# A change to a kernel

A Trainium2 kernel in Tile. Each change is traced through the code before it is run; then its result is given, and at the end why.

## The inputs

From the reference program:

~~~python
D_MODEL = 2048
BATCH = 1
SEQ = 512
DEPTH = 1
CHUNK = 64
HEAD_DIM = 128
N_HEADS_SB = 8
N_HEADS_FOX = 8
W_SB = N_HEADS_SB * HEAD_DIM
W_FOX = N_HEADS_FOX * HEAD_DIM
MIX_WIDTH = W_SB + W_FOX
IN_COLS = 3 * W_SB + 3 * W_FOX + N_HEADS_FOX
D_FF = 4 * D_MODEL
Q_BLOCK = 128
EPS = 1e-6
kernel_name = "hybrid_stickbreaking_fox_block"
_drawn_inputs = setup_inputs
def setup_inputs(seed: int = 0) -> dict:
    key = jax.random.key(seed)
    ks = jax.random.split(key, 12)
    f32 = jnp.float32
    x = jax.random.normal(ks[0], (BATCH, SEQ, D_MODEL), f32)
    g_attn = 1.0 + 0.05 * jax.random.normal(ks[1], (DEPTH, D_MODEL), f32)
    w_in = jax.random.normal(ks[2], (DEPTH, D_MODEL, IN_COLS), f32) * D_MODEL ** -0.5
    b_f = jax.random.uniform(ks[3], (DEPTH, N_HEADS_FOX), f32, 1.0, 4.0)
    g_out_sb = 1.0 + 0.05 * jax.random.normal(ks[4], (DEPTH, W_SB), f32)
    g_out_fox = 1.0 + 0.05 * jax.random.normal(ks[5], (DEPTH, W_FOX), f32)
    w_out = jax.random.normal(ks[6], (DEPTH, MIX_WIDTH, D_MODEL), f32) * MIX_WIDTH ** -0.5
    g_mlp = 1.0 + 0.05 * jax.random.normal(ks[7], (DEPTH, D_MODEL), f32)
    w_up = jax.random.normal(ks[8], (DEPTH, D_MODEL, D_FF), f32) * D_MODEL ** -0.5
    w_down = jax.random.normal(ks[9], (DEPTH, D_FF, D_MODEL), f32) * D_FF ** -0.5
    g_final = 1.0 + 0.05 * jax.random.normal(ks[10], (D_MODEL,), f32)
    return {"x": x, "g_attn": g_attn, "w_in": w_in, "b_f": b_f,
            "g_out_sb": g_out_sb, "g_out_fox": g_out_fox, "w_out": w_out,
            "g_mlp": g_mlp, "w_up": w_up, "w_down": w_down, "g_final": g_final}
def setup_inputs(seed=0):
    import zlib
    import numpy as np
    out = dict(_drawn_inputs(seed))
    spreads = {}
    factors = {}
    for name, (base, spread) in spreads.items():
        noise = np.random.default_rng([zlib.crc32(name.encode()), seed]).standard_normal(out[name].shape)
        drawn = base * np.exp(spread * noise) if base else spread * noise
        out[name] = __import__('jax').numpy.asarray(drawn.astype(out[name].dtype))
    for name, factor in factors.items():
        out[name] = (out[name] * factor).astype(out[name].dtype)
    return out
~~~

## The kernel

This version passes the check below. Parts that the changes do not touch are left out, as marked.

~~~python
from contextlib import ExitStack
import concourse.bass as bass
import concourse.tile as tile
from concourse import mybir
from concourse._compat import with_exitstack
from concourse.masks import make_identity
F32 = mybir.dt.float32
F32R = mybir.dt.float32r
AF = mybir.ActivationFunctionType
ALU = mybir.AluOpType
PSUM = bass.MemoryType.PSUM
P = 128
NT = 512
TB = NT // P
D = 2048
KC = D // P
NH = 8
DFF = 4 * D
EPS = 1e-6
SCALE = P ** -0.5
NEG = -1.0e30
WSB = NH * P
O1 = 6 * WSB
NU = DFF // P // 2
NV = 3 * P
# ... lines 26 to 28 left out
def block_kernel(ctx, tc, x, g_attn, w_in, b_f, g_out_sb, g_out_fox, w_out, g_mlp, w_up, w_down, g_final, y):
# ... lines 30 to 34 left out
    cp = ctx.enter_context(tc.tile_pool(name="const", bufs=1))
    wp = ctx.enter_context(tc.tile_pool(name="w", bufs=3))
    gates = cp.tile([P, TB, NH], F32, name="gates")
    cp.tile([P, 64], F32, name="pad0")
# ... lines 39 to 42 left out
    def split(hi, lo, src, scale=None):
        if scale is None:
            ins = act.copy(hi, src)
            lows[0] = dve.tensor_tensor(lo, src, hi.bitcast(F32), op=ALU.subtract)
        else:
            ins = act.mul(hi, src, scale)
            lows[0] = dve.scalar_tensor_tensor(lo, src, scale, hi.bitcast(F32), op0=ALU.mult, op1=ALU.subtract)
        return ins
    more_parts, turn = [], [0]
    def hi_lo(n):
# ... lines 53 to 56 left out
        return [wp.tile([P, 2 * NT], F32R, tag=f"w{c}", name=f"w{c}")[:, :n] for c in "hl"]
# ... lines 58 to 61 left out
    def rsqrt(out, v, a, b):
        act.activation(a, v, AF.Ln)
        act.activation(a, a, AF.Exp, scale=-0.5)
        dve.scalar_tensor_tensor(b, a, -0.5, v, op0=ALU.mult, op1=ALU.mult)
        dve.tensor_tensor(b, b, a, op=ALU.mult)
        dve.scalar_tensor_tensor(out, b, 1.5, a, op0=ALU.add, op1=ALU.mult)
    def row_rstd(ss, name):
        v = cp.tile([P, TB], F32, name=name + "v")
        dve.tensor_reduce(v, ss, axis=mybir.AxisListType.X, op=ALU.add)
        dve.tensor_scalar(v, v, 1.0 / D, EPS, op0=ALU.mult, op1=ALU.add)
        a = cp.tile([P, TB], F32, name=name + "a")
        b = cp.tile([P, TB], F32, name=name + "b")
        rsqrt(v, v, a, b)
        return v
    def u_tile(c):
        return tuple(up.tile([P, NT], F32R, tag=f"u{p}{c}", name=f"u{p}") for p in "hl")
    ident = cp.tile([P, P], F32, name="ident")
    make_identity(nc, ident)
    g_rows = cp.tile([KC, P], F32, name="g_rows")
    act.dma_start(g_rows, g_attn[0].rearrange("(h p) -> h p", p=P))
    act.preload_act_table_set("natural_log_exp_and_others")
    g_in = cp.tile([P, KC], F32, name="g_in")
    g_rest = cp.tile([P, KC + 2 * NH], F32, name="g_rest")
    g_up, g_sb, g_fx = g_rest[:, :KC], g_rest[:, KC:KC + NH], g_rest[:, KC + NH:]
    bf = cp.tile([P, NH], F32, name="bf")
    eps = cp.tile([P, 1], F32, name="eps")
    pool.memset(eps, EPS)
    cp.tile([P, 8], F32, name="pad1")
    sums = cp.tile([P, TB, 4], F32, name="ss1")
    ss1, last_sum, before_last = sums[:, :, :2], sums[:, 0, 2:3], sums[:, 1, 2:3]
    ss2 = cp.tile([P, TB, 4], F32, name="ss2")
    ss3 = cp.tile([P, TB, 4], F32, name="ss3")
# ... lines 94 to 102 left out
    h4 = [[form1.tile([P, 4, NT], F32R, tag=EARLY[2 * i + j], name=f"h{c}{i}") for j, c in enumerate("HL")] for i in range(KC // 4)]
    hH, hL = ([h4[k // 4][c][:, k % 4, :] for k in range(KC)] for c in range(2))
# ... lines 105 to 107 left out
    K8 = KC // 2
    def v_columns(h):
        return 2 * WSB + h * P if h < NH else o0 + 2 * WSB + (h - NH) * P
    class Plan:
        def __init__(self):
            self.jobs = []
        def at(self, t, f, *args):
            self.jobs.append((t, len(self.jobs), f, args))
        def run(self):
            for _, _, f, args in sorted(self.jobs, key=lambda j: j[:2]):
                f(*args)
    class Piece:
        def __init__(self, src, a, b):
            self.src, self.a, self.b = src, a, b
        def load(self):
            self.raw = wp.tile([P, self.a, self.b], F32, tag="wraw", name="wraw")
            sp.dma_start(self.raw, self.src)
        def source(self):
            return self.raw
        def cast(self):
            self.hi, self.lo = (w.rearrange("p (a b) -> p a b", a=self.a) for w in hi_lo(self.a * self.b))
            act.copy(self.hi, self.source())
        def low(self):
            lows[0] = dve.tensor_tensor(self.lo, self.source(), self.hi.bitcast(F32), op=ALU.subtract)
        def plan(self, plan, load, cast, low):
            plan.at(load, self.load)
            plan.at(cast, self.cast)
            plan.at(low, self.low)
            return self
    def q_piece(i, which, half):
        h = order[i]
        c0 = (o0 if h >= NH else 0) + h % NH * P + which * WSB
        return Piece(w_in[half * K8 * P:(half + 1) * K8 * P, c0:c0 + P].rearrange("(a p) c -> p a c", p=P), K8, P)
# ... lines 141 to 143 left out
    with ExitStack() as stage:
        vf = stage.enter_context(tc.tile_pool(name="vf", bufs=1, reuse_waits="tile"))
        vq = [stage.enter_context(tc.tile_pool(name="vq0", bufs=1, side="right", reuse_waits="tile"))]
        vps = [stage.enter_context(tc.tile_pool(name=f"v{c}", bufs=1, space=PSUM, reuse_waits="tile")) for c in "xyz"]
        trp = stage.enter_context(tc.tile_pool(name="tr0", bufs=2, space=PSUM, reuse_waits="tile"))
        HALVES = slice(0, 4), slice(4, 8)
        x1 = vf.tile([P, 2, K8, 2 * P], F32, tag="e0", name="x1")
        x11, x21 = x1[:, 0], x1[:, 1]
        x12, f5 = (vf.tile([P, K8, 2 * P], F32, tag=f"e{i}", name=name) for i, name in ((1, "x12"), (2, "f5")))
        def bank(c):
            return vps["xyz".index(c)].tile([P, 2, NT], F32, tag=c, name=f"v{c}")
        def vtile(i):
            return vq[min(i, 1)].tile([P, K8, NV], F32, tag=f"q{i}", name=f"q{i}")
        def stored(i):
            return vq[0].tile([P, 2, NV], F32, tag=f"s{i}", name=f"s{i}")
# ... lines 159 to 162 left out
        plan = Plan()
# ... lines 164 to 166 left out
        def load_x(k, n):
# ... lines 168 to 174 left out
        def turn_x(k):
# ... lines 176 to 178 left out
        def x_high(k):
            act.mul(hH[k], turned[k], g_in[:, k:k + 1])
        def x_low(k):
            dve.scalar_tensor_tensor(hL[k], turned[k], g_in[:, k:k + 1], hH[k].bitcast(F32), op0=ALU.mult, op1=ALU.subtract)
        def x_more(k):
            act.mul(x1[:, :, k, :], turned[k].rearrange("p (s n) -> p s n", s=2), g_in[:, k:k + 1])
        def x_sum(k):
            g, a = g_in[:, k:k + 1], k - K8
            dve.scalar_tensor_tensor(f5[:, a, :], turned[k][:, 2 * P:], g, x21[:, a, :], op0=ALU.mult, op1=ALU.add)
            dve.tensor_scalar(x12[:, a, :], turned[k][:, :2 * P], g, None, op0=ALU.mult)
        def square_x(half, t):
            x_ = xt[half][:, :, t, :]
            act.activation(x_, x_, AF.Square, accum_out=ss1[:, t, half:half + 1])
        Y, Z = bank("y"), bank("z")
        first_ps = [Y[:, 0], Y[:, 1], Z[:, 0], Z[:, 1]]
# ... lines 194 to 228 stand in the diff
            s, j = int(name[0]) - 1, int(name[1]) - 1
            c0 = v_columns(order[2 if group == 1 else 8]) + j * NV
            for a in range(0, K8, 2):
                sp.dma_start(t_[:, a:a + 2], vrows[s][:, a:a + 2, c0:c0 + NV])
        plan.at(mm_at[6], load_quadrant, 1, "21", 0)
        TV = mm_at[KC - 1] + step - 0.2
        rows_ = xr.tile([KC + 2 * NH, P], F32, name="rows")
        def load_rows():
            i = 0
            for r in (g[0].rearrange("(h p) -> h p", p=P) for g in (g_mlp, g_out_sb, g_out_fox)):
                act.dma_start(rows_[i:i + r.shape[0], :], r)
                i += r.shape[0]
            act.dma_start(bf, b_f.to_broadcast([P, NH]))
# ... lines 242 to 256 stand in the diff
            if i == 0:
                first_v[0] = wp.tile([P, TB, 2 * P], F32, tag="wraw", name="v0")
            act.copy(first_v[0][:, 2 * i:2 * i + 2], ps[:, :, :2 * P])
# ... lines 260 to 267 stand in the diff
                self.a, self.b, self.first = 2, NV, first
                self.names = {1: ("11",), 2: ("21",), 3: ("22",), 5: ("11", "12", "11"), 6: ("11", "22", "11"),
                              4: ("21", "21", "11"), 7: ("12", "22", "12")}[p]
            def source(self):
                return quads[self.group][self.names[0]][:, self.a0:self.a0 + 2]
            def sum(self):
                out, u, v = (quads[self.group][n][:, self.a0:self.a0 + 4] for n in self.names)
                dve.tensor_tensor(out, u, v, op=ALU.subtract)
            def left(self, k):
                p = self.p
                if p in (1, 2, 4):
                    i, j = {1: (0, 0), 2: (1, 0), 4: (1, 1)}[p]
                    return [h[k + i * K8][:, j * 2 * P:(j + 1) * 2 * P] for h in (hH, hL)]
                return [h[:, k, :] for h in S[p]]
            def multiply(self):
                ps = self.T[0]
                for t in range(2):
                    ts = slice(t * P, (t + 1) * P)
                    for i in range(2):
                        k = self.a0 + i
                        lh, ll = self.left(k)
                        mm3(ps[:, t, :NV], lh[:, ts], ll[:, ts], self.hi[:, i, :], self.lo[:, i, :],
                            self.first and k == 0, k == K8 - 1)
# ... lines 291 to 297 stand in the diff
                w = Product(p, group, a, T, new is not None)
# ... lines 299 to 331 stand in the diff
            for i in range(2):
                act.mul(out[:, i, :], T[0][:, i, :NV], r1s[0][:, t0 + i:t0 + i + 1])
        def added(name, T, t0, group, j):
            out = keep[name]
            for i in range(2):
# ... lines 337 to 349 stand in the diff
            xr_cm.__exit__(None, None, None)
            vq.append(stage.enter_context(tc.tile_pool(name="vq1", bufs=1, side="right", reuse_waits="tile")))
            for name, i in (("11", 1), ("12", 2), ("22", 3)):
                load_quadrant(1, name, i)
        plan.at(TV + 3.6, open_quads)
        for group in (1, 2):
# ... lines 356 to 365 stand in the diff
            plan.at(t + 4 * TP + 0.6, saved, "12", lambda: stored(0), T["y"], 0)
            product(4, group, X4, t + 4 * TP, "x")
            product(7, group, T["y"], t + 5 * TP)
            plan.at(t + 6 * TP + 0.5, added, "22", T["y"], 2, group, 1)
            plan.at(t + 6 * TP + 0.5, saved, "21", third, T["y"], 2)
            plan.at(t + 6 * TP + 1.9, added, "21", X4, 2, group, 0)
# ... lines 372 to 381 stand in the diff
                plan.at(t + 7 * TP - 1.0, load_quadrant, 2, "22", 3)
        first_piece.plan(plan, TV + 13 * TP, TV + 14 * TP - 3.5, TV + 14 * TP - 1.5)
        plan.run()
    acc_cms = [tc.tile_pool(name=f"acc{c}", bufs=2, space=PSUM, reuse_waits="tile") for c in "ab"]
    accs = [cm.__enter__() for cm in acc_cms]
    acc_turn = [0]
    class acc:
        @staticmethod
        def tile(*args, **kwargs):
            acc_turn[0] += 1
            return accs[1 - acc_turn[0] % 2].tile(*args, **kwargs)
# ... lines 393 to 397 left out
    with tc.tile_pool(name="att", bufs=1, side="right", reuse_waits="tile") as at, \
            tc.tile_pool(name="attp", bufs=1, space=PSUM, reuse_waits="tile") as atp:
# ... lines 400 to 408 left out
        r1, fl = r1s[0], gates
        u_of, v_of, ps_of, now = {}, {}, {}, {}
        plan = Plan()
# ... lines 412 to 416 left out
        def widen_r1():
            w = now["rw"] = at.tile([P, NT], F32, tag="uh4", name="rw")
            for t in range(TB):
                dve.tensor_copy(w[:, t * P:(t + 1) * P], r1[:, t:t + 1].to_broadcast([P, P]))
# ... lines 421 to 424 left out
        def gates_1():
            for t in range(TB):
                dve.scalar_tensor_tensor(fl[:, t, :], fl[:, t, :], r1[:, t:t + 1], bf, op0=ALU.mult, op1=ALU.add)
            dve.tensor_copy(utri, tri)
            dve.tensor_copy(onesr, one)
        def gates_2():
            act.activation(fe, fl, AF.Abs)
            act.activation(fe, fe, AF.Exp, scale=-1.0)
            act.activation(fe, fe, AF.Ln, bias=1.0)
            dve.scalar_tensor_tensor(fl, fl, 0.0, fe, op0=ALU.min, op1=ALU.subtract)
# ... lines 435 to 441 left out
        def gates_4():
            act.copy(cq, now["cps"][:, :, :NH])
            dve.tensor_tensor(cq, cq, now["cps"][:, :, NH:], op=ALU.add)
# ... lines 445 to 452 left out
        def project(i, which, piece, half, k0, k1):
            if half == 0 and k0 == 0:
                ps_of[i, which] = acc.tile([P, NT], F32, tag="acc", name="accq")
            for a in range(k0, k1):
                k = half * K8 + a
                mm3(ps_of[i, which], piece.hi[:, a, :], piece.lo[:, a, :], hH[k], hL[k], k == 0, k == KC - 1)
        def scale_u(i, which):
            f = now["qf"] = at.tile([P, NT], F32, tag="uh4", name="qf")
            ps = ps_of.pop((i, which))
            if which:
                dve.tensor_tensor(f, ps, rb, op=ALU.mult)
            else:
                dve.scalar_tensor_tensor(f, ps, SCALE, rb, op0=ALU.mult, op1=ALU.mult)
# ... lines 466 to 468 left out
        def low_u(i, which):
            hi, lo = u_of[i, which]
            dve.tensor_tensor(lo, now["qf"], hi.bitcast(F32), op=ALU.subtract)
        def v_tiles():
            return tuple(at.tile([P, TB, 2 * P], F32R, tag=f"v{c}", name=f"v{c}", bufs=2) for c in "hl")
        def load_v(n):
            group, i = [(0, 0), (1, 0), (1, 1), (1, 2), (2, 0), (2, 1), (2, 2)][n]
            now["vr"] = at.tile([P, TB, 2 * P], F32, tag="vr", name="vr")
            sp.dma_start(now["vr"], vd[group][:, :, i * 2 * P:(i + 1) * 2 * P])
        def high_v(n):
            v_of[n] = v_tiles()
            if n == 0:
                for t in range(TB):
                    act.mul(v_of[n][0][:, t], now["vr"][:, t], r1[:, t:t + 1])
            else:
                act.copy(v_of[n][0], now["vr"])
        def low_v(n):
            vh, vl = v_of[n]
            if n == 0:
                for t in range(TB):
                    dve.scalar_tensor_tensor(vl[:, t], now["vr"][:, t], r1[:, t:t + 1], vh[:, t].bitcast(F32), op0=ALU.mult, op1=ALU.subtract)
            else:
                dve.tensor_tensor(vl, now["vr"], vh.bitcast(F32), op=ALU.subtract)
# ... lines 492 to 497 left out
        class Head:
# ... lines 499 to 508 left out
            def plan_sb(self, plan, t):
# ... lines 510 to 513 left out
                def soft():
                    act.activation(self.w, self.w, AF.Exp, scale=-1.0)
                    act.activation(self.w, self.w, AF.Ln, bias=1.0)
                def maxed():
                    dve.scalar_tensor_tensor(self.w, self.s, 0.0, self.w, op0=ALU.max, op1=ALU.add)
                    causal(self.w, ALU.is_gt, 0.0)
                def scan():
                    for r in rows(self.w):
                        dve.tensor_tensor_scan(r[:, ::-1], r[:, ::-1], r[:, ::-1], 0.0, op0=ALU.add, op1=ALU.max)
                    dve.tensor_tensor(self.w, self.s, self.w, op=ALU.subtract)
                def weights():
                    act.activation(self.w, self.w, AF.Exp)
# ... lines 526 to 528 left out
            def plan_fox(self, plan, t):
                h = self.h - NH
                def load():
                    self.cb = at.tile([P, NT], F32, tag="ul5", name="cb")
                    sp.dma_start(self.cb, ckd[h:h + 1, :].to_broadcast([P, NT]))
                def start():
                    w = self.w = wide("w")
                    for i, r in enumerate(rows(self.s)):
                        dve.scalar_tensor_tensor(rows(w)[i], r, cq[:, i, h:h + 1], self.cb[:, :(i + 1) * P], op0=ALU.add, op1=ALU.add)
                    causal(w, ALU.is_ge, NEG)
                def maxed():
                    ml = at.tile([P, P], F32, tag="ml", name="ml")
                    self.mx, self.l = ml[:, :TB], ml[:, 16:16 + TB]
                    for i, r in enumerate(rows(self.w)):
                        dve.tensor_reduce(self.mx[:, i:i + 1], r, axis=mybir.AxisListType.X, op=ALU.max)
                    dve.tensor_scalar(self.mx, self.mx, -1.0, None, op0=ALU.mult)
                def soft():
                    for i, r in enumerate(rows(self.w)):
                        act.activation(r, r, AF.Exp, bias=self.mx[:, i:i + 1], accum_out=self.l[:, i:i + 1])
                def scale():
                    dve.reciprocal(self.l, self.l)
                    for i, r in enumerate(rows(self.w)):
                        dve.tensor_scalar(r, r, self.l[:, i:i + 1], None, op0=ALU.mult)
                for dt, f in ((-4.0, load), (10.85, start), (14.6, maxed), (16.8, soft), (20.1, scale)):
# ... lines 553 to 567 left out
            def p_low(self):
                dve.tensor_tensor(self.pl, self.pt[:, :1280], self.ph.bitcast(F32), op=ALU.subtract)
            def product(self):
                v, hs = v_of[self.i // 2], slice(self.i % 2 * P, (self.i % 2 + 1) * P)
                if self.i == 2 * NH - 1:
                    oq = atp.tile([P, 1536], F32, tag="s", name="oq")
                    self.o, self.q = oq[:, :NT], oq[:, NT:2 * NT]
                else:
                    self.o, self.q = atp.tile([P, NT], F32, tag="o", name="o"), None
                for j in range(TB):
                    n = NT - j * P
                    js = slice(OFF_T[j], OFF_T[j] + n)
                    last_heads[0] = mm3(self.o[:, j * P:], v[0][:, j, hs], v[1][:, j, hs], self.ph[:, js], self.pl[:, js], j == 0, j == TB - 1)
# ... lines 581 to 596 left out
            def square_low(self):
                dve.tensor_tensor(self.sl, self.sq, self.sh.bitcast(F32), op=ALU.subtract)
# ... lines 599 to 603 left out
            def norm_1(self):
                act.activation(self.ra, self.q, AF.Ln, scale=1.0 / P, bias=eps)
                act.activation(self.ra, self.ra, AF.Exp, scale=-0.5)
            def norm_2(self):
                gv = g_sb[:, self.h:self.h + 1] if self.h < NH else g_fx[:, self.h - NH:self.h - NH + 1]
                sq, va, ra = self.sq, self.va, self.ra
                dve.scalar_tensor_tensor(sq, self.q, P * EPS, ra, op0=ALU.add, op1=ALU.mult)
                dve.tensor_tensor(sq, sq, ra, op=ALU.mult)
                dve.scalar_tensor_tensor(va, sq, -3.0 * P, ra, op0=ALU.add, op1=ALU.mult)
                dve.scalar_tensor_tensor(mixed[:, self.h, :], self.os, gv, va, op0=ALU.mult, op1=ALU.mult)
        class WeightSums:
            def __init__(self, m, ds, place):
                self.m, self.ds, self.place, self.n = m, ds, place, len(ds) * NT
            def load(self, sides=(0, 1)):
                if 0 in sides:
                    self.b = self.place()
                    self.q = [self.b[:, i] for i in range(4)]
                for s in sides:
                    src = w_out[(2 * self.m + s) * P:(2 * self.m + s + 1) * P].rearrange("p (j c) -> p j c", j=2)
                    sp.dma_start(self.b[:, 2 * s:2 * s + 2], src[:, :, self.ds[0] * NT:self.ds[0] * NT + self.n])
            def high(self, i):
                self.both = at.tile([P, 2, NT], F32R, tag="thi", name="tboth")
                act.copy(self.both[:, 0], self.q[(0, 2)[i]][:, :NT])
            def low(self, i):
                dve.tensor_tensor(self.both[:, 1], self.q[(0, 2)[i]][:, :NT], self.both[:, 0].bitcast(F32), op=ALU.subtract)
                sp.dma_start(wraws[i][:, self.m // 2, :, self.m % 2], self.both.bitcast(F32))
            def sum(self, i):
                out, u, v = ((0, 1, 0), (1, 3, 1), (3, 3, 0), (2, 2, 3))[i]
                dve.tensor_tensor(self.q[out], self.q[u], self.q[v], op=ALU.subtract)
            def high_6(self):
                self.hi = at.tile([P, 2, NT], F32R, tag="thi", name="thi")[:, 0]
                act.copy(self.hi, self.q[3][:, :NT])
            def low_6(self):
                t2 = self.q[3][:, :NT]
                dve.tensor_tensor(t2.bitcast(F32R), t2, self.hi.bitcast(F32), op=ALU.subtract)
                sp.dma_start(whigh[:, self.m // 2, self.m % 2], self.hi.bitcast(F32))
            def store(self, q0=0, q1=4):
                sp.dma_start(wsums[:, self.m // 2, q0:q1, self.ds[0]:self.ds[0] + len(self.ds), self.m % 2],
# ... lines 642 to 662 stand in the diff
            if step == 0 and t == 0:
                banks = [accs[1].tile([P, NT], F32, tag="acc", name="accv") for _ in range(2)]
                now["v"] = [banks[t_ // 2][:, t_ % 2 * 2 * P:(t_ % 2 + 1) * 2 * P] for t_ in range(TB)]
            ts = slice(t * P, (t + 1) * P)
            for i in range(4):
                k = 4 * step + i
                mm3(now["v"][t], hH[k][:, ts], hL[k][:, ts], pieces[step].hi[:, i, :], pieces[step].lo[:, i, :],
                    k == 0 and t % 2 == 0, k == KC - 1)
        def take_last_values():
            vh, vl = v_of[NH - 1] = v_tiles()
            for t in range(TB):
                split(vh[:, t, :], vl[:, t, :], now["v"][t], r1[:, t:t + 1])
            last_heads[2] = lows[0]
        TRI, TPER = 0.681, 27.05
        heads = [Head(i) for i in range(2 * NH)]
        T0 = 0.0
        begin_ = [T0 - 21.8] + [T0 + 0.0 + TPER * n for n in range(2 * NH)]
        for n in range(2 * NH + 1):
            t = TPER * n
            i_s, i_o = n - 1, n - 2
            if n < 2 * NH:
                pieces = []
                for a, (which, hf) in enumerate(((0, 0), (0, 1), (1, 0), (1, 1))):
                    if n + a == 0:
                        pieces.append(first_piece)
                        continue
                    cast, low = ((-11.7, -6.9), (0.3, 5.4), (5.6, 10.9), (12.45, 13.95))[a]
                    if n == 1 and a == 0:
                        cast, low = -7.0, -5.0
                    if n == 0:
                        cast, low = ((0, 0), (0.3, 1.5), (3.0, 5.0), (10.9, 13.0))[a]
                    pieces.append(q_piece(n, which, hf).plan(plan, t + cast - 16, t + cast, t + low))
# ... lines 695 to 697 left out
                for a, k0, k1, dt in marks:
                    plan.at(t + dt, project, n, (0, 0, 1, 1)[a], pieces[a], a % 2, k0, k1)
                for which, dt in ((0, 21.4), (1, TPER + 0.3)):
# ... lines 701 to 703 left out
            else:
                pieces = []
                for a in range(4):
                    c = v_columns(order[2 * NH - 2])
                    k0 = 4 * a
                    w = Piece(w_in[k0 * P:(k0 + 4) * P, c:c + 2 * P].rearrange("(a p) c -> p a c", p=P), 4, 2 * P)
                    cast, low = ((-11.7, -6.9), (0.3, 3.3), (9.0, 10.0), (13.0, 14.5))[a]
                    pieces.append(w.plan(plan, t + cast - 16, t + cast, t + low))
                unit = 0
                for a in range(4):
                    for tt in range(TB):
                        dt = 1.45 * unit + (0 if unit < 2 else 1.95) + (0 if unit < 13 else 1.1)
                        plan.at(t + dt, last_values, pieces, a, tt)
# ... lines 717 to 719 left out
            if 0 <= i_s < 2 * NH:
                H = heads[i_s]
                ts = t + 6.45 if n < 2 * NH else t + 2.95
                plan.at(ts, H.scores)
                (H.plan_sb if H.h < NH else H.plan_fox)(plan, ts - 6.45)
                tp = t + 23.3 if n < 2 * NH else t + 2.9 + 1.95 + 1.45 * 11 - 0.05
                plan.at(tp, H.turn)
                plan.at(tp + 1.2, H.p_high)
# ... lines 728 to 736 stand in the diff
                plan.at(t + 2.7, H.square)
                plan.at(t + 4.6, H.square_low)
                plan.at(t + 6.0, H.norm_sums)
                plan.at(t + 6.55, H.norm_1)
                plan.at(t + 7.95, H.norm_2)
        for i, dt in ((2 * NH - 2, 1.0), (2 * NH - 1, 3.0)):
            H = heads[i]
            plan.at(t_end + dt, H.product)
            plan.at(t_end + dt + 2.0, H.square)
            plan.at(t_end + dt + 3.7, H.square_low)
            plan.at(t_end + dt + 4.5, H.norm_sums)
            plan.at(t_end + dt + 5.0, H.norm_1)
            plan.at(t_end + dt + 6.3, H.norm_2)
        for dt, f in ((5.4, widen_r1), (6.0, turn_r1), (6.7, lambda: act.copy(rb, now["rb"])), (6.8, gates_1), (8.0, gates_2), (10.8, gates_3),
# ... lines 751 to 759 stand in the diff
    for cm in acc_cms[::-1]:
        cm.__exit__(None, None, None)
    form2 = ctx.enter_context(tc.tile_pool(name="form2", bufs=1, reuse_waits="tile"))
    class form:
        @staticmethod
        def tile(*args, tag, **kwargs):
            return (form1 if tag in EARLY else form2).tile(*args, tag=tag, **kwargs)
    G_ORDER = (1, 2, 6, 5, 7, 3, 4)
    G = {p: [form.tile([P, NH, 2 * P], F32R, tag=ROOMS[2 * i + c], name=f"g{p}") for c in range(2)]
         for i, p in enumerate(G_ORDER)}
    F = {p: [None, None] for p in A_ORDER}
    def f_parts(p, a):
        t_ = F[p][a // 2 % 2]
        return [t_[:, a // 4 * 2 + a % 2, c, :] for c in range(2)]
# ... lines 774 to 782 left out
    def a_source(p, c, s=None):
        a11, a21, a12, a22 = (c[:, :, i, j:j + 2 * P] for i in range(2) for j in (0, 2 * P))
        s = a22 if s is None else s
        if p == 5:
            dve.tensor_tensor(s, a21, a22, op=ALU.add)
        if p == 6:
            dve.tensor_tensor(s, s, a11, op=ALU.subtract)
        if p == 7:
            dve.tensor_tensor(a21, a11, a21, op=ALU.subtract)
        if p == 3:
            dve.tensor_tensor(a12, a12, s, op=ALU.subtract)
# ... lines 794 to 796 left out
    class Unit:
        def __init__(self, u):
# ... lines 799 to 803 left out
            if u >= 2:
                self.load(0)
                self.load(1)
            self.A = None
            self.both = u >= 2
        def load(self, i, a=slice(0, KC // 2)):
            if a.start == 0:
                self.raw = rw.tile([P, KC // 2, 2 * P], F32, tag="rw", name="wu")
                self.b.append([self.raw[:, :, j * P:(j + 1) * P] for j in range(2)])
            sp.dma_start(self.raw[:, a], self.rows[i][:, a])
        def source(self, p):
            (b11, b12), (b21, b22) = self.b
            if p == 5:
                dve.tensor_tensor(b11, b12, b11, op=ALU.subtract)
            if p == 6:
                dve.tensor_tensor(b11, b22, b11, op=ALU.subtract)
            if p == 4:
                dve.tensor_tensor(b21, b21, b11, op=ALU.subtract)
            if p == 7:
                dve.tensor_tensor(b12, b22, b12, op=ALU.subtract)
# ... lines 824 to 851 left out
        def product(self, p):
            ins = self.multiply(p, self.parts(p))
            self.finish(p)
            return ins
        def copies(self, p):
# ... lines 857 to 867 left out
            at_ = {6: (1, t1), 2: (0, t1), 7: (1, t2), 4: (0, t2)}.get(p)
            if at_ is not None:
                ps = self.B if p == 2 else self.A
                act.copy(self.c[:, at_[0], at_[1]], ps[:, :2 * P])
                act.copy(self.m6 if p == 6 else self.l[:, at_[0], at_[1]], ps[:, 2 * P:])
        def sums(self, p):
            t1, t2 = slice(0, 2 * P), slice(2 * P, NT)
            if p == 7:
                for q, ps in ((self.c, self.C[:, :2 * P]), (self.l, self.C[:, 2 * P:])):
                    dve.tensor_tensor(q[:, 1, t2], q[:, 1, t2], ps, op=ALU.add)
            if p == 3:
                dve.tensor_tensor(self.c[:, 1, t1], self.c[:, 1, t1], self.C[:, :2 * P], op=ALU.add)
                dve.tensor_tensor(self.l[:, 1, t1], self.m6, self.C[:, 2 * P:], op=ALU.add)
                dve.tensor_tensor(self.c, self.c, self.l, op=ALU.add)
# ... lines 882 to 885 left out
        def finish(self, p):
# ... lines 887 to 906 left out
            if p == 7:
                dve.tensor_tensor(self.c[:, 1, t2], self.m, self.C, op=ALU.add)
            if p == 2:
                dve.tensor_tensor(self.c[:, 0, t1], self.m1, self.B, op=ALU.add)
            if p == 4:
                act.copy(self.c[:, 0, t2], self.A)
            if p == 3:
                dve.tensor_tensor(self.c[:, 1, t1], self.m6, self.C, op=ALU.add)
# ... lines 915 to 917 left out
    A, B, C = (q.tile([P, 2, NT], F32, name=f"acco{c}") for c, q in zip("abc", (aps, bps, cps)))
# ... lines 919 to 924 left out
    def parts_at(pool_, tag):
        t_ = pool_.tile([P, 2, 2 * NT], F32R, tag=tag, name="wx")
        return [t_[:, 0], t_[:, 1]]
    px_cm = tc.tile_pool(name="px", bufs=1, reuse_waits="tile")
    px = px_cm.__enter__()
    def out_piece(p, db, m0):
        hi, lo = (w.rearrange("p (a b) -> p a b", a=2) for w in hi_lo(2 * NT))
        if db == 0 and p in (1, 2):
            begun_ = [sp.dma_start(w.bitcast(F32), wraws[p - 1][:, m0 // 2, i]) for i, w in enumerate((hi, lo))][1]
        elif db == 0 and p == 6:
# ... lines 935 to 947 left out
    def out_weights(p, db, m0):
        raw = wp.tile([P, 2, NT], F32, tag="wraw", name="wo")
# ... lines 950 to 957 left out
    first_loads = [(u, k, slice(a, a + 2)) for u in range(2) for k in range(2) for a in range(0, KC // 2, 2)]
    hr, quarter = [[None, None], [None, None]], {}
    def begin(t, j, db):
        if t + j + db == 0:
            quarter[t, j] = wp.tile([P, 2, NT], F32, tag="wraw", name="x2")
# ... lines 963 to 965 left out
    def take(p, db):
        q, ps = {1: ((0, 0), A[db]), 5: ((1, 1), C), 6: ((0, 1), A[db]), 2: ((0, 0), B[db]), 7: ((1, 1), A[db]),
                 3: ((0, 1), C), 4: ((1, 0), A[db])}[p]
        for t in range(2) if p == 4 else [slice(0, 2)]:
            dve.tensor_tensor(quarter[q][:, t, :], quarter[q][:, t, :], ps[:, t, :], op=ALU.add)
# ... lines 971 to 986 left out
    def take_squares():
        t0, n, x_ = squares.pop(0)
# ... lines 989 to 995 left out
    for db in range(2):
# ... lines 997 to 1020 left out
        for i, p in enumerate(G_ORDER):
# ... lines 1022 to 1036 left out
            if db == 0 and p == 5:
# ... lines 1038 to 1040 left out
                rw = ctx.enter_context(tc.tile_pool(name="rw", bufs=5, side="right", reuse_waits="tile"))
# ... lines 1042 to 1083 left out
        st = wp.tile([P, 2, 2, 2 * P], F32R, tag="wraw", name="st")
# ... lines 1085 to 1095 left out
        st = wp.tile([P, 2, NT], F32R, tag="wraw", name="su")
# ... lines 1097 to 1110 left out
    def load_b(group, db):
# ... lines 1112 to 1114 left out
        for s in range(2):
            for j in range(2):
                t_ = rw.tile([P, n, NT], F32, tag="rw", name="wd")
                c0 = j * 2 * NT + db * NT
# ... lines 1119 to 1158 left out
    def add_residual(p, db):
        t0, j = {2: (0, 0), 3: (0, 1), 4: (1, 0), 7: (1, 1)}[p]
        r = wp.tile([P, 2, NT], F32, tag="wraw", name="xr")
# ... lines 1162 to 1194 left out
    dve.tensor_reduce(v2, ss2, axis=mybir.AxisListType.X, op=ALU.add)
    dve.tensor_scalar(v2, v2, 1.0 / D, EPS, op0=ALU.mult, op1=ALU.add)
    ev = cp.tile([P, TB], F32, name="ev")
    dve.scalar_tensor_tensor(ev, v2, EPS, v2, op0=ALU.mult, op1=ALU.mult)
# ... lines 1199 to 1228 left out
        if w is not None and k not in srcs and k not in rooms:
# ... lines 1230 to 1232 left out
        if w is not None and k not in rooms:
# ... lines 1234 to 1237 left out
        if w is not None and k in srcs:
# ... lines 1239 to 1241 left out
    def form_low():
# ... lines 1243 to 1293 left out
    M1.append(mps2.tile([P, 2, NT], F32, tag="m1", name="m1_1"))
# ... lines 1295 to 1299 left out
    def last_weights(n, at_):
# ... lines 1301 to 1303 left out
        for u in range(2):
            t_ = at_[u]([P, 2, 2, NT], f"ws{n}_{u}")
# ... lines 1306 to 1309 left out
    def last_hidden(u, *tiles):
        us[u] = []
        for i in range(2):
            t_ = tiles[i]([P, 2, NT], f"us{u}_{i}")
# ... lines 1314 to 1316 left out
    pieces = [(p, db) for db in range(2) for p in (2, 3, 7, 4)]
# ... lines 1318 to 1372 left out
    in_w = lambda shape, name: wp.tile(shape, F32R, tag="wraw", name=name)
# ... lines 1374 to 1411 left out
        v, a, b_ = (cp.tile([P, 1], F32, name=f"{c}3{t}") for c in "vab")
# ... lines 1413 to 1418 left out
        act.activation(a, a, AF.Exp, scale=-0.5)
# ... lines 1420 to 1480 left out
def kernel(**inputs):
# ... lines 1482 to 1487 left out
    arrays, args = {}, []
    for name in _INS:
        a = _np.ascontiguousarray(inputs[name])
        arrays[f"in_{name}_dram"] = a
        args.append(nc.dram_tensor(f"in_{name}_dram", a.shape, _mybir.dt.from_np(a.dtype), kind="ExternalInput").ap())
    for i, (shape, dtype) in enumerate(_OUTS):
        dt = _mybir.dt.from_np(_np.dtype(dtype))
        args.append(nc.dram_tensor(f"out_{i}_dram", shape, dt, kind="ExternalOutput").ap())
# ... lines 1496 to 1500 left out
~~~

## The check

Each version is built for the chip and then run in the instruction-level simulator with its race detector on. The run must end, and the outputs must be finite and agree with the reference within bounds. A version can fail by a data race, a semaphore race, a deadlock, NaN or inf, wrong values, a read of memory that it has not written, or a refusal by the build. The simulator fills memory that was never written with NaN and refuses most reads of bytes that still belong to an earlier tile. Tile gives a tile its slot at its first write; tiles of one tag take their slots in the order in which the code first writes them, while other ready work may be reordered; a deadlock over slots is found when the kernel is built.

## Change 1, to the kernel above

~~~diff
--- before.py
+++ after.py
@@ -194,35 +194,48 @@
         w_rows = w_in.rearrange("(s a p) c -> a p s c", s=2, p=P)
         c0, m = v_columns(order[0]), 2 * P + NH
         w_of = {}
-        def first_values(j, piece, i):
-            for t in range(TB):
+        def first_values(j, piece, i, half):
+            for t in (2 * half, 2 * half + 1):
                 ts = slice(t * P, (t + 1) * P)
                 mm3(first_ps[t][:, :m], hH[j][:, ts], hL[j][:, ts], piece.hi[:, i, :], piece.lo[:, i, :], j == 0, j == KC - 1)
         seq = [j for k in range(K8) for j in (k, k + K8)]
-        t0, step = 6.5, 1.95
+        t0, step = 6.5, 1.93
         mm_at = {j: t0 + step * n for n, j in enumerate(seq)}
         LOADS = {0: 1, 1: 1, 2: 2, 4: 4}
-        for n, j in enumerate(seq):
+        pieces = {}
+        for j in (0, K8):
+            pieces[j] = Piece(w_rows[0][:, j // K8:j // K8 + 1, c0:c0 + m], 1, m), 0
+        for k in range(1, K8):
+            w = Piece(w_rows[k][:, :, c0:c0 + m], 2, m)
+            pieces[k], pieces[k + K8] = (w, 0), (w, 1)
+        begin = [(load_x, 0, 1), (pieces[0][0].load,), (load_x, 8, 1), (pieces[8][0].load,), (load_x, 1, 1), (load_x, 9, 1),
+                 (pieces[1][0].load,), (load_x, 2, 2), (load_x, 10, 2), (pieces[2][0].load,), (pieces[3][0].load,),
+                 (load_x, 4, 4), (load_x, 12, 4)]
+        for i, (f, *args) in enumerate(begin):
+            plan.at(-50 + i, f, *args)
+        for j in seq:
             k, t = j % K8, mm_at[j]
-            if k in LOADS:
-                plan.at(-50 + k + j / KC, load_x, j, LOADS[k])
-            plan.at(t - 3.0, turn_x, j)
-            plan.at(t - 2.5, x_high, j)
-            plan.at(t - 1.7, x_low, j)
+            plan.at(t - 2.95 if j else -1.0, turn_x, j)
+            plan.at(t - 2.2, x_high, j)
+            plan.at(t - 1.45, x_low, j)
             if j < K8:
-                plan.at(t - 1.8, x_more, j)
+                plan.at(t - 1.5, x_more, j)
             else:
-                plan.at(t - 0.9, x_sum, j)
+                plan.at(t - 0.7, x_sum, j)
+            w, i = pieces[j]
             if k == 0:
-                piece = Piece(w_rows[0][:, j // K8:j // K8 + 1, c0:c0 + m], 1, m).plan(plan, -50 + k + j / KC, t - 2.2, t - 1.0)
-                plan.at(t, first_values, j, piece, 0)
+                plan.at(t - 2.1, w.cast)
+                plan.at(t - 1.3, w.low)
             elif j < K8:
-                piece = Piece(w_rows[k][:, :, c0:c0 + m], 2, m).plan(plan, -50 + k + 0.6 if k in LOADS else t - 9, t - 1.1, t - 0.95)
-                plan.at(t, first_values, j, piece, 0)
-                plan.at(t + step, first_values, j + K8, piece, 1)
+                if k > 3:
+                    plan.at(t - 13, w.load)
+                plan.at(t - 3.2, w.cast)
+                plan.at(t - 2.6, w.low)
+            for half in range(2):
+                plan.at(t + 0.74 * half, first_values, j, w, i, half)
         plan.at(-60, columns, g_in, g_rows, KC)
         for t in range(TB):
-            plan.at(mm_at[3] + 2 * step * (t + 1) + 0.3, square_x, 0, t)
+            plan.at(mm_at[4 + t] - 0.8, square_x, 0, t)
         quads = {1: {}, 2: {}}
         def load_quadrant(group, name, i):
             t_ = quads[group][name] = vtile(i)
@@ -242,15 +255,16 @@
         def take_rows():
             columns(g_rest, rows_, KC + 2 * NH)
             dve.tensor_scalar(g_rest[:, KC:], g_rest[:, KC:], -0.5 / P, None, op0=ALU.mult)
-        plan.at(mm_at[4], load_rows)
-        plan.at(TV - 0.1, take_rows)
+        plan.at(mm_at[3] - 0.8, load_rows)
+        plan.at(TV + 0.6, take_rows)
         def sums_of_x(p, a):
             out, u, v = {7: (x21, x11, x21), 6: (x11, f5, x11)}[p]
             dve.tensor_tensor(out[:, a], u[:, a], v[:, a], op=ALU.subtract)
-        plan.at(mm_at[5] + 1.0, sums_of_x, 7, HALVES[0])
-        plan.at(mm_at[6] + 1.0, sums_of_x, 6, HALVES[0])
+        plan.at(mm_at[5] - 0.7, sums_of_x, 7, HALVES[0])
+        plan.at(mm_at[6] - 0.7, sums_of_x, 6, HALVES[0])
+        plan.at(mm_at[7] - 0.6, sums_of_x, 7, HALVES[1])
         for t in range(TB):
-            plan.at(TV + 0.2 + t, square_x, 1, t)
+            plan.at(TV - 2.4 + (0, 1.8, 3.6, 5.6)[t], square_x, 1, t)
         S = {}
         first_v = [None]
         def copy_first(i, ps):
@@ -260,8 +274,8 @@
             act.copy(gates[:, 2 * i:2 * i + 2], ps[:, :, 2 * P:m])
             if i == 1:
                 sp.dma_start(vd[0], first_v[0])
-        plan.at(TV + 1.0, copy_first, 0, Y)
-        plan.at(TV + 4.0, copy_first, 1, Z)
+        plan.at(TV + 4.3, copy_first, 0, Y)
+        plan.at(TV + 6.5, copy_first, 1, Z)
         class Product(Piece):
             def __init__(self, p, group, a, T, first):
                 self.p, self.a0, self.T, self.group = p, a, T, group
@@ -291,7 +305,7 @@
         def new_bank(T, c):
             T[0] = bank(c)
         TP = 8.45
-        def product(p, group, T, t, new=None, leads=(6.9, 4.3, 2.4)):
+        def product(p, group, T, t, new=None, leads=(6.4, 4.2, 2.6)):
             if new is not None:
                 plan.at(t - 0.01, new_bank, T, new)
             for n, a in enumerate(range(0, K8, 2)):
@@ -299,33 +313,33 @@
                 tm = t + TP / 4 * n
                 if len(w.names) > 1 and a % 4 == 0:
                     plan.at(tm - leads[0], w.sum)
-                plan.at(tm - leads[1], w.cast)
-                plan.at(tm - leads[2], w.low)
+                if group == 1 and p == 2:
+                    plan.at(t + (-3.3, -1.5, 0.3, 2.3)[n], w.cast)
+                    plan.at(t + (-1.5, -0.3, 2.2, 4.0)[n], w.low)
+                elif group == 1 and p == 1:
+                    plan.at(t + (-3.35, -1.25, 0.85, 2.95)[n], w.cast)
+                    plan.at(t + (-2.45, -0.15, 1.95, 4.15)[n], w.low)
+                else:
+                    plan.at(tm - leads[1], w.cast)
+                    plan.at(tm - leads[2], w.low)
                 plan.at(tm, w.multiply)
-        PLACES = {5: (3, 4), 6: (5, 6), 7: (1, 2)}
-        f3 = []
+        PLACES = {5: (3, 4), 6: (5, 6), 7: (3, 4), 3: (5, 6)}
         def last_sum_of_x(a):
-            f = wp.tile([P, 4, 2 * P], F32, tag="wraw", name="f3")
-            dve.tensor_tensor(f, x12[:, a], x11[:, a], op=ALU.subtract)
-            f3.append(f)
+            dve.tensor_tensor(x12[:, a], x12[:, a], x11[:, a], op=ALU.subtract)
         def form_tiles(p):
-            if p == 3:
-                t_ = vf.tile([P, 2, K8, 2 * P], F32R, tag="e0", name="s3")
-                S[p] = [t_[:, 0], t_[:, 1]]
-            else:
-                S[p] = [vf.tile([P, K8, 2 * P], F32R, tag=f"e{i}", name=f"s{p}") for i in PLACES[p]]
+            S[p] = [vf.tile([P, K8, 2 * P], F32R, tag=f"e{i}", name=f"s{p}") for i in PLACES[p]]
         def form_source(p, i):
-            return f3[i] if p == 3 else {5: f5, 6: x11, 7: x21}[p][:, HALVES[i]]
+            return {5: f5, 6: x11, 7: x21, 3: x12}[p][:, HALVES[i]]
         def form_high(p, i):
             if i == 0:
                 form_tiles(p)
             act.copy(S[p][0][:, HALVES[i]], form_source(p, i))
         def form_low(p, i):
             dve.tensor_tensor(S[p][1][:, HALVES[i]], form_source(p, i), S[p][0][:, HALVES[i]].bitcast(F32), op=ALU.subtract)
-        def make_left(p, t):
+        def make_left(p, high, low):
             for i in range(2):
-                plan.at(t + 2.0 * i, form_high, p, i)
-                plan.at(t + 2.0 * i + 1.2, form_low, p, i)
+                plan.at(TV + high[i], form_high, p, i)
+                plan.at(TV + low[i], form_low, p, i)
         keep = {}
         def saved(name, tile_, T, t0):
             out = keep[name] = tile_()
@@ -337,13 +351,24 @@
                 dve.scalar_tensor_tensor(out[:, i, :], T[0][:, i, :NV], r1s[0][:, t0 + i:t0 + i + 1], out[:, i, :], op0=ALU.mult, op1=ALU.add)
             sp.dma_start(vd[group][:, t0:t0 + 2, j * NV:(j + 1) * NV], out)
         r1s = [None]
+        r1_ab = [cp.tile([P, TB], F32, name=f"r1{c}") for c in "vab"]
+        def r1_begin():
+            v, a, b = r1_ab
+            dve.tensor_reduce(v, ss1, axis=mybir.AxisListType.X, op=ALU.add)
+            dve.tensor_scalar(v, v, 1.0 / D, EPS, op0=ALU.mult, op1=ALU.add)
+            act.activation(a, v, AF.Ln)
+            act.activation(a, a, AF.Exp, scale=-0.5)
         def take_r1():
-            r1s[0] = row_rstd(ss1, "r1")
-        plan.at(TV + 7.3, take_r1)
-        plan.at(TV + 9.5, sums_of_x, 6, HALVES[1])
-        plan.at(TV + 8.4, sums_of_x, 7, HALVES[1])
+            v, a, b = r1_ab
+            dve.scalar_tensor_tensor(b, a, -0.5, v, op0=ALU.mult, op1=ALU.mult)
+            dve.tensor_tensor(b, b, a, op=ALU.mult)
+            dve.scalar_tensor_tensor(v, b, 1.5, a, op0=ALU.add, op1=ALU.mult)
+            r1s[0] = v
+        plan.at(TV + 5.0, r1_begin)
+        plan.at(TV + 7.5, take_r1)
+        plan.at(TV + 1.0, sums_of_x, 6, HALVES[1])
         for i in range(2):
-            plan.at(TV + 34.0 + 1.2 * i, last_sum_of_x, HALVES[i])
+            plan.at(TV + 36.5 + 8.0 * i, last_sum_of_x, HALVES[i])
         def third():
             return wp.tile([P, 2, NV], F32, tag="wraw", name="s2")
         def open_quads():
@@ -356,10 +381,10 @@
             t = TV + 7 * TP * (group - 1)
             T = {c: [None] for c in "xyz"}
             X4 = [None]
-            product(2, group, T["x"], t, "x", (6.9, 4.3, 2.4) if group == 2 else (0, 4.0, 2.2))
-            plan.at(t + TP + 0.6, saved, "11", lambda: stored(0), T["x"], 0)
-            product(1, group, T["y"], t + TP, "y", (6.9, 4.3, 2.4) if group == 2 else (0, 2.2, 1.1))
-            plan.at(t + 2 * TP + 0.6, added, "11", T["y"], 0, group, 0)
+            product(2, group, T["x"], t, "x", (6.9, 4.3, 2.4) if group == 2 else (0, 0, 0))
+            plan.at(t + TP + (5.0 if group == 1 else 0.6), saved, "11", lambda: stored(0), T["x"], 0)
+            product(1, group, T["y"], t + TP, "y")
+            plan.at(t + 2 * TP + (4.6 if group == 1 else 0.6), added, "11", T["y"], 0, group, 0)
             product(5, group, T["z"], t + 2 * TP, "z")
             plan.at(t + 3 * TP + 0.6, saved, "22", lambda: stored(1), T["z"], 2)
             product(6, group, T["y"], t + 3 * TP)
@@ -372,10 +397,10 @@
             product(3, group, T["z"], t + 6 * TP)
             plan.at(t + 7 * TP + 0.6, added, "12", T["z"], 0, group, 1)
             if group == 1:
-                make_left(5, t + 2 * TP - 6.5)
-                make_left(6, t + 3 * TP - 6.0)
-                make_left(7, t + 5 * TP - 6.0)
-                make_left(3, t + 6 * TP - 6.0)
+                make_left(5, (8.0, 10.2), (9.2, 11.8))
+                make_left(6, (12.5, 18.5), (16.2, 20.0))
+                make_left(7, (27.5, 30.0), (29.0, 33.0))
+                make_left(3, (38.0, 45.6), (40.2, 47.0))
                 plan.at(t + 5 * TP - 1.0, load_quadrant, 2, "21", 0)
                 plan.at(t + 5 * TP - 0.9, load_quadrant, 2, "11", 1)
                 plan.at(t + 6 * TP - 1.0, load_quadrant, 2, "12", 2)
@@ -642,21 +667,24 @@
                              self.b[:, q0:q1].rearrange("p q (d c) -> p q d c", c=NT))
         def whole(m, t):
             w = WeightSums(m, (0, 1), lambda: mixed[:, :NH].rearrange("p (q a) n -> p q (a n)", a=2))
-            for dt, f in ((-15.0, lambda: w.load((0,))), (2.7, lambda: w.load((1,))), (21.5, lambda: w.high(0)), (22.3, lambda: w.low(0)), (TPER + 1.75, lambda: w.high(1)),
+            for dt, f in ((-15.0 if m else 6.5, lambda: w.load((0,))), (2.7 if m else 6.6, lambda: w.load((1,))),
+                          (21.5, lambda: w.high(0)), (22.3, lambda: w.low(0)), (TPER + 1.75, lambda: w.high(1)),
                           (TPER + 2.5, lambda: w.low(1)), (TPER + 3.3, lambda: w.sum(0)), (TPER + 6.7, lambda: w.sum(1)), (TPER + 6.8, lambda: w.store(0, 2)),
-                          (TPER + 9.2, lambda: w.sum(2)), (TPER + 24.7, lambda: w.sum(3)),
+                          (TPER + 9.2, lambda: w.sum(2)), (TPER + 17.5, lambda: w.sum(3)),
                           (2 * TPER + 1.75, w.high_6), (2 * TPER + 2.5, w.low_6), (2 * TPER + 2.6, lambda: w.store(2, 4))):
                 plan.at(t + dt, f)
-        def half(m, d, t):
+        def half(m, d, n):
+            t = TPER * n
             w = WeightSums(m, (d,), lambda: at.tile([P, 2, 1280], F32, tag="ws", name="ws")
                            .rearrange("p a b -> p (a b)")[:, :4 * NT].rearrange("p (q n) -> p q n", q=4))
-            jobs = [(-12.0, w.load)]
+            jobs = [(8.3, w.load)]
             if d == 0:
-                jobs += [(1.75, lambda: w.high(0)), (2.5, lambda: w.low(0)), (3.3, lambda: w.sum(0)), (5.4, lambda: w.high(1)),
-                         (6.7, lambda: w.low(1)), (21.5, lambda: w.sum(1)), (23.6, lambda: w.sum(2)), (23.8, w.high_6),
-                         (24.4, lambda: w.sum(3)), (25.0, w.low_6), (25.1, w.store)]
+                c = 23.2 if n > 7 else 16.4
+                jobs += [(c, lambda: w.high(0)), (c + 0.7, lambda: w.low(0)), (c + 1.2, lambda: w.sum(0)), (c + 2.0, lambda: w.sum(1)),
+                         (TPER + 1.75, lambda: w.high(1)), (TPER + 2.4, lambda: w.low(1)), (TPER + 3.1, lambda: w.sum(2)), (TPER + 3.8, lambda: w.sum(3)),
+                         (TPER + 5.6, w.high_6), (TPER + 6.4, w.low_6), (TPER + 6.5, w.store)]
             else:
-                jobs += [(2.5, lambda: w.sum(0)), (3.3, lambda: w.sum(1)), (6.7, lambda: w.sum(2)), (23.6, lambda: w.sum(3)), (23.7, w.store)]
+                jobs += [(23.7, lambda: w.sum(0)), (24.4, lambda: w.sum(1)), (25.1, lambda: w.sum(2)), (TPER + 2.4, lambda: w.sum(3)), (TPER + 2.5, w.store)]
             for dt, f in jobs:
                 plan.at(t + dt, f)
         def last_values(pieces, step, t):
@@ -728,9 +756,9 @@
                 plan.at(tp + 2.5, H.p_low)
                 if i_s % 2 == 0 and i_s < 2 * NH - 2:
                     p_ = i_s // 2
-                    plan.at(t - 10.0, load_v, p_)
-                    plan.at(t + 16.5, high_v, p_)
-                    plan.at(t + 23.65, low_v, p_)
+                    plan.at(t - 12.0, load_v, p_)
+                    plan.at(t + (5.4 if i_s >= NH else 16.5), high_v, p_)
+                    plan.at(t + (6.3 if i_s >= NH else 23.65), low_v, p_)
             if 0 <= i_o < 2 * NH - 2:
                 H = heads[i_o]
                 plan.at(t + 0.68, H.product)
@@ -751,9 +779,10 @@
                       (12.0, gates_4), (13.4, gates_5), (14.0, gates_6)):
             plan.at(dt, f)
         for m in range(4):
-            whole(m, TPER * (2 * m + 1))
-        for n, (m, d) in ((9, (5, 1)), (10, (6, 0)), (11, (6, 1)), (12, (7, 0)), (13, (7, 1)), (0, (4, 0)), (1, (5, 0)), (2, (4, 1))):
-            half(m, d, TPER * n)
+            whole(m, TPER * 2 * m)
+        for m in range(4, NH):
+            half(m, 0, 2 * m - 1)
+            half(m, 1, 2 * m)
         plan.run()
     manual.__exit__(None, None, None)
     up_cm.__exit__(None, None, None)
~~~

### Trace

**1. Hunks in order.**
- First stage: `first_values` gains `half`; step becomes 1.93; pieces are built before the loop; load order is fixed by `begin`; `square_x` times move. Touches "wraw", "w*", `first_ps` banks y and z.
- `load_rows`, `take_rows`, `sums_of_x`, `square_x`, `copy_first`: times only. `sums_of_x(7, HALVES[1])` moves to the front.
- `product`: new leads, with special cast/low times for group 1, p 1 and 2.
- `PLACES`: 7 moves from tags e1, e2 to e3, e4; 3 moves from e0 to e5, e6. `last_sum_of_x` works in place in x12. `make_left` takes explicit times.
- `row_rstd` is replaced by `r1_begin` and `take_r1`, with tiles `r1v`, `r1a`, `r1b`.
- `saved`/`added` "11" of group 1 move later.
- `whole` and `half`: new times and rounds; tags "ws", "thi", and `mixed`.
- `load_v`, `high_v`, `low_v` times.

**2. First values.** Does each k still open and close its accumulation once? `seq` is 0, 8, 1, 9, … 7, 15. Half 0 runs t = 0, 1 (bank y), half 1 runs t = 2, 3 (bank z). Each t gets `j == 0` first and `j == KC - 1` last, and 15 is last in `seq`. For k = 1, `pieces[1] = (w, 0)` and `pieces[9] = (w, 1)`; `w.cast` is planned once, at j = 1, t - 3.2, before both uses. For k = 0 and 8 each piece has its own cast and low. k = 1..3 load in `begin`, k > 3 at t - 13. Loads of x: 0, 8, 1, 9, (2,2), (10,2), (4,4), (12,4) cover all 16. Closed.

**3. Order of casts against uses.** For j = 0, t = 6.5: turn_x at -1.0, x_high 4.3, x_low 5.05, cast 4.4, low 5.2, product 6.5. For k = 1, t = 10.36: cast 7.16, low 7.76. Every name is set before it is read.

**4. x sums.** `sums_of_x(7, HALVES[1])` at `mm_at[7] - 0.6` writes x21[4:8] = x11 - x21. Has `x_sum(15)` read the old x21[7]? `mm_at[7]` = 6.5 + 1.93·14 = 33.52, so the sum is at 32.92. `x_sum(15)` is at `mm_at[15] - 0.7` = 35.45 - 0.7 = 34.75, and it reads `x21[:, a, :]` with a = 7. `x_sum(14)` is at `mm_at[14] - 0.7` = 31.59 - 0.7 = 30.89, before. Thus for a = 7 the sum goes first, and `x_more(7)`, which writes x1[:, :, 7], is at 33.52 - 1.5 = 32.02, also before it. So f5[7] would be x22 + (x11 - x21) in place of x22 + x21. That looks wrong, unless `f5` is meant otherwise.

**5. Testing that against the other half.** `sums_of_x(7, HALVES[0])` is at `mm_at[5] - 0.7` = 25.8 - 0.7 = 25.1. The last `x_sum` of half 0 is j = 11, at `mm_at[11] - 0.7` = 20.01 - 0.7 = 19.31, before the sum, so f5[0:4] uses plain x21. Before the change, HALVES[1] was summed at TV + 8.4, after all x_sum. So in the new version f5[7] mixes forms: step 4 stands. It would give finite wrong values if the kernel built.

**6. Left factors.** `PLACES = {5: (3, 4), 6: (5, 6), 7: (3, 4), 3: (5, 6)}`, with pool `vf` at bufs=1. So s7 takes the only slots of s5, and s3 those of s6. Who still reads s5 after s7's first write? `left` returns `[h[:, k, :] for h in S[p]]`, and `S[5]` is set once, by `form_tiles(5)`; `make_left` is planned only under `if group == 1`. Yet `product(5, group, T["z"], t + 2 * TP, "z")` and `product(6, group, T["y"], t + 3 * TP)` run for both groups. Group 1 multiplies p = 5 at TV + 16.9 to 23.2. s7's first write is `form_high(7, 0)` at TV + 27.5. Group 2 multiplies p = 5 from TV + 7·8.45 + 16.9 = TV + 76.05, still from the tile `S[5]` that held e3, e4. Nothing forms it again. The old places kept all four pairs apart (e3/e4, e5/e6, e1/e2, e0), so both groups could read them.

**7. Can another order serve?** A slot is handed over once all accessors of the earlier tile are done. s7 waits for group 2's product 5. That product writes the second tile of bank z (`new="z"`, bufs=1), which waits for the first z tile, last read by group 1's `added "12"` after product 3. Product 3 of group 1 reads s3, which waits for s6, last read by group 2's product 6. That writes the second y tile, which waits for the first, into which group 1's product 7 accumulates (`product(7, group, T["y"], …)`). Product 7 reads s7. The chain closes on itself, whatever the order of ready work.

**8. In-place x12.** `last_sum_of_x` writes x12[HALVES[0]] at TV + 36.5, `form_high(3, 0)` reads it at TV + 38.0; HALVES[1] at 44.5 and 45.6. x11 was changed by `sums_of_x(6)` for both halves, as before. No trouble by itself.

**9. r1.** `r1_begin` at TV + 5.0: the last `square_x(1, 3)` is at TV - 2.4 + 5.6 = TV + 3.2. `take_r1` at TV + 7.5 sets `r1s[0]`; the first `saved` is at TV + 13.45. Written before read.

**10. Weight sums.** `whole(3)` has t = 6T; `high_6` falls at 8T + 1.75, `low_6` at 8T + 2.5. `half(4, 0, 7)` has `high(1)` at 8T + 1.75 and `low(1)` at 8T + 2.4. Both use tag "thi", with no bufs given in a bufs=1 pool. If `high_6` comes first, the next "thi" tile waits for `low_6`, which is written after `half`'s `low(1)`. On a strictly kept order that is a second wait in a circle; where `low_6` may move ahead it resolves. The lines that set the ordering mode are left out, so this remains only possible. "ws" itself is orderly: a load at nT + 8.3 follows the previous store at nT + 6.5 or nT + 2.5.

**11. Mixed.** `whole(m)` loads q0, q1 at 2mT - 15; the previous `sum(2)`, the last reader of q0, is at 2mT - 17.85, and its `store(0, 2)` at 2mT - 20.25. Load of q2, q3 at 2mT + 2.7 follows `store(2, 4)` at 2mT + 2.6. Closed.

**12. Weighing.** Certain on every schedule is the circle of steps 6 and 7, over slots e3 to e6 and banks y and z. It is met while the kernel is built, before any number exists. The wrong f5[7] of steps 4 and 5 would show only in a run, and the "thi" collision is only possible. The forecast is a deadlock over slots, with s7's first write waiting for the second group's reads of s5.

Verdict before the run: it deadlocks (chance of passing: 3 in 100).

### Result

The version deadlocked.

~~~text
DeadlockException: Deadlock detected!
Tile q0_963 (needed by I-964, InstDMACopy from kernel.py::245) is waiting for a slot of tag 'q0' (without tag= or offset=, a tile's tag is its name) of pool 'vq0' (bufs=1); all of that tag's slots are held by q0_475.
Tile q1_968 (needed by I-969, InstDMACopy from kernel.py::245) is waiting for a slot of tag 'q1' (without tag= or offset=, a tile's tag is its name) of pool 'vq1' (bufs=1); all of that tag's slots are held by q1_601.
Tile q2_1040 (needed by I-1041, InstDMACopy from kernel.py::245) is waiting for a slot of tag 'q2' (without tag= or offset=, a tile's tag is its name) of pool 'vq1' (bufs=1); all of that tag's slots are held by q2_606.
Tile q3_1118 (needed by I-1119, InstDMACopy from kernel.py::245) is waiting for a slot of tag 'q3' (without tag= or offset=, a tile's tag is its name) of pool 'vq1' (bufs=1); all of that tag's slots are held by q3_611.
Tile s7_849 (needed by I-851, InstTensorCopy from kernel.py::336) is waiting for a slot of tag 'e3' of pool 'vf' (bufs=1); all of that tag's slots are held by s5_661.
If the tiles on a line above must be live at the same time, raise bufs= for their tag or give some of them another tag.
  line 1525, in kernel: with _tile.TileContext(nc, schedule_with_timeline_sim=True) as tc:
~~~

## Trying a fix

Steps 6 and 7 found it: `s7_849` waits for tag `e3`, held by `s5_661`, which group 2 still multiplies; the q0 to q3 waits are the second group's loads. Factors need the old places. Steps 4 and 10 name two further slips, mended here too.

~~~diff
--- before.py
+++ after.py
@@ -263,5 +263,5 @@
         plan.at(mm_at[5] - 0.7, sums_of_x, 7, HALVES[0])
         plan.at(mm_at[6] - 0.7, sums_of_x, 6, HALVES[0])
-        plan.at(mm_at[7] - 0.6, sums_of_x, 7, HALVES[1])
+        plan.at(mm_at[KC - 1] - 0.6, sums_of_x, 7, HALVES[1])
         for t in range(TB):
             plan.at(TV - 2.4 + (0, 1.8, 3.6, 5.6)[t], square_x, 1, t)
@@ -324,11 +324,18 @@
                     plan.at(tm - leads[2], w.low)
                 plan.at(tm, w.multiply)
-        PLACES = {5: (3, 4), 6: (5, 6), 7: (3, 4), 3: (5, 6)}
+        PLACES = {5: (3, 4), 6: (5, 6), 7: (1, 2)}
+        f3 = []
         def last_sum_of_x(a):
-            dve.tensor_tensor(x12[:, a], x12[:, a], x11[:, a], op=ALU.subtract)
+            f = wp.tile([P, 4, 2 * P], F32, tag="wraw", name="f3")
+            dve.tensor_tensor(f, x12[:, a], x11[:, a], op=ALU.subtract)
+            f3.append(f)
         def form_tiles(p):
-            S[p] = [vf.tile([P, K8, 2 * P], F32R, tag=f"e{i}", name=f"s{p}") for i in PLACES[p]]
+            if p == 3:
+                t_ = vf.tile([P, 2, K8, 2 * P], F32R, tag="e0", name="s3")
+                S[p] = [t_[:, 0], t_[:, 1]]
+            else:
+                S[p] = [vf.tile([P, K8, 2 * P], F32R, tag=f"e{i}", name=f"s{p}") for i in PLACES[p]]
         def form_source(p, i):
-            return {5: f5, 6: x11, 7: x21, 3: x12}[p][:, HALVES[i]]
+            return f3[i] if p == 3 else {5: f5, 6: x11, 7: x21}[p][:, HALVES[i]]
         def form_high(p, i):
             if i == 0:
@@ -369,5 +376,5 @@
         plan.at(TV + 1.0, sums_of_x, 6, HALVES[1])
         for i in range(2):
-            plan.at(TV + 36.5 + 8.0 * i, last_sum_of_x, HALVES[i])
+            plan.at(TV + 26.0 + 0.7 * i, last_sum_of_x, HALVES[i])
         def third():
             return wp.tile([P, 2, NV], F32, tag="wraw", name="s2")
@@ -672,5 +679,5 @@
                           (TPER + 2.5, lambda: w.low(1)), (TPER + 3.3, lambda: w.sum(0)), (TPER + 6.7, lambda: w.sum(1)), (TPER + 6.8, lambda: w.store(0, 2)),
                           (TPER + 9.2, lambda: w.sum(2)), (TPER + 17.5, lambda: w.sum(3)),
-                          (2 * TPER + 1.75, w.high_6), (2 * TPER + 2.5, w.low_6), (2 * TPER + 2.6, lambda: w.store(2, 4))):
+                          (2 * TPER + 1.1, w.high_6), (2 * TPER + 1.7, w.low_6), (2 * TPER + 2.6, lambda: w.store(2, 4))):
                 plan.at(t + dt, f)
         def half(m, d, n):
~~~

The four factor pairs again have separate slots. Both last sums read x12 by TV + 26.7, before s7 takes e1 and e2 at TV + 27.5; s3 takes e0 after TV + 33.0. The f3 tiles hold two of three "wraw" slots until TV + 47.0, before `third`. The sum for factor 7 now follows `x_sum(15)`, and `low_6` precedes the half's `high(1)`. The remaining risk is a slot order in left-out attention lines or another fault hidden so far. Chance of passing: 77 in 100.

The patched version passed the check.

The run confirms that separate slots remove the deadlock, and that the version with all seven edits passes; it was not run on a chip. It proves neither the moved sum nor the "thi" change alone. The patch cures the slot fault but gives up the in-place x12 sums and the new places. The forecast's "until TV + 47.0" holds for one f3 tile; the first is last read at TV + 40.2. Its "before s7 takes e1 and e2 at TV + 27.5" holds for e1 alone: the e2 tile is first written by `form_low(7, 0)` at TV + 29.0. Its "Factors need the old places" says too much: what they need is separate slots. Its remark about left-out attention lines was a guess.

## Why change 1 failed

A slot passes on only after the last access to its tile, and the pool `vf` has `bufs=1`. The message shows the wait and `bufs=1`; `product` in both groups with `make_left` only `if group == 1` sets how long each factor lives. Before the change, all four pairs had slots of their own.

The second fault is one of program order: a sum written in place over x21 must come after every `x_sum` that reads its columns, or f5 takes the wrong operand.

On a chip. The build stops while the instructions are being ordered, so no program exists and nothing reaches a chip.

The trace in hindsight. The forecast of the trace was right. Step 6 decided it, and step 7 closes the chain.

Step 7 miscounts: "the second tile of bank z", "the first z tile" and "the second y tile". `Y, Z = bank("y"), bank("z")` already took the first of each, so group 2's are the third and wait for the second. The chain holds.

Steps 4 and 5 found a second fault. In the patched version the sum is at 35.45 - 0.6 = 34.85, after `x_sum(15)` at 34.75. Its effect was not run by itself.

Step 10 leaned on left-out ordering lines. No run settles that doubt; the patched version moves `low_6` to 8·TPER + 1.7, before `high(1)` at 8·TPER + 1.75.

To carry over. When tiles formed once in a one-slot pool are given shared tags, find the last loop trip that reads the earlier tile; if that trip must wait, through slots or data, for work that needs the later tile, the later tile can never get the slot.
